# A change to a kernel

A Trainium2 kernel in raw Bass. Each change is traced through the code before it is run; then its result is given, and at the end why.

## The inputs

From the reference program:

~~~python
D_MODEL = 1024
BATCH = 1
SEQ = 1024
DEPTH = 1
HEAD_DIM = 64
MIX_WIDTH = D_MODEL
NSA_HEADS = (MIX_WIDTH // 2) // HEAD_DIM
NSA_KV_GROUPS = 2
NSA_GROUP_SIZE = NSA_HEADS // NSA_KV_GROUPS
NSA_WIDTH = NSA_HEADS * HEAD_DIM
NSA_KV_WIDTH = NSA_KV_GROUPS * HEAD_DIM
CMP_BLOCK = 32
CMP_STRIDE = 16
CMP_HIDDEN = 256
SEL_BLOCK = 64
SEL_TOPK = 16
SEL_FORCE = 1e4
WINDOW = 512
Q_BLOCK = 128
RWKV_HEADS = (MIX_WIDTH - NSA_WIDTH) // HEAD_DIM
RWKV_WIDTH = RWKV_HEADS * HEAD_DIM
DECAY_LORA = 64
AAA_LORA = 64
GATE_LORA = 128
RWKV_GN_EPS = 64e-5
D_FF = 2816
MEM_TOKENS = 256
MEM_HEADS = 4
MEM_HEAD_DIM = D_MODEL // MEM_HEADS
ROPE_THETA = 10000.0
NORM_EPS = 1e-6
NEG_INF = -1e30
NSA_SPLITS = (NSA_WIDTH,) + (NSA_KV_WIDTH,) * 6 + (3 * NSA_HEADS,)
RWKV_SPLITS = (RWKV_WIDTH,) * 3 + (DECAY_LORA, AAA_LORA, GATE_LORA)
NSA_COLS = sum(NSA_SPLITS)
RWKV_COLS = sum(RWKV_SPLITS)
IN_COLS = NSA_COLS + RWKV_COLS
kernel_name = 'hybrid_nsa_rwkv7_macaron_block'
~~~

The reference program's inputs, by name, type and shape:

~~~text
x: float32 [1, 1024, 1024]
mem: float32 [1, 256, 1024]
ffn1_pre_g: float32 [1, 1024]
ffn1_w_gate: float32 [1, 1024, 2816]
ffn1_w_up: float32 [1, 1024, 2816]
ffn1_w_down: float32 [1, 2816, 1024]
ffn1_post_g: float32 [1, 1024]
mix_pre_g: float32 [1, 1024]
w_in: float32 [1, 1024, 3096]
cmp_pe_k: float32 [1, 32, 64]
cmp_w1_k: float32 [1, 2048, 256]
cmp_w2_k: float32 [1, 256, 64]
cmp_pe_v: float32 [1, 32, 64]
cmp_w1_v: float32 [1, 2048, 256]
cmp_w2_v: float32 [1, 256, 64]
nsa_out_g: float32 [1, 512]
rwkv_mu: float32 [1, 1792]
rwkv_w0: float32 [1, 512]
rwkv_w2: float32 [1, 64, 512]
rwkv_a0: float32 [1, 512]
rwkv_a2: float32 [1, 64, 512]
rwkv_g2: float32 [1, 128, 512]
rwkv_k_k: float32 [1, 512]
rwkv_k_a: float32 [1, 512]
rwkv_r_k: float32 [1, 512]
rwkv_gn_g: float32 [1, 512]
rwkv_gn_b: float32 [1, 512]
w_out: float32 [1, 1024, 1024]
mix_post_g: float32 [1, 1024]
mem_pre_g: float32 [1, 1024]
mem_kv_g: float32 [1, 1024]
mem_wq: float32 [1, 1024, 1024]
mem_wk: float32 [1, 1024, 1024]
mem_wv: float32 [1, 1024, 1024]
mem_wo: float32 [1, 1024, 1024]
mem_post_g: float32 [1, 1024]
ffn2_pre_g: float32 [1, 1024]
ffn2_w_gate: float32 [1, 1024, 2816]
ffn2_w_up: float32 [1, 1024, 2816]
ffn2_w_down: float32 [1, 2816, 1024]
ffn2_post_g: float32 [1, 1024]
~~~

## The kernel

This version passes the check below. Parts that the changes do not touch are left out, as marked.

~~~python
from contextlib import ExitStack, contextmanager, nullcontext
import numpy as np
import concourse.bass as bass
from concourse import mybir
P = 128
F32 = mybir.dt.float32
F32R = mybir.dt.float32r
ALU = mybir.AluOpType
ACT = mybir.ActivationFunctionType
AX_X = mybir.AxisListType.X
D = 1024
T = 1024
KD = D // P
TT = T // P
HALF = 512
NORM_EPS = 1e-6
GROUP_EPS = 64e-5
class Core:
# ... lines 19 to 21 left out
    def sem(self, name):
        self.taken.append(self.nc.alloc_semaphore(name=name))
# ... lines 24 to 40 left out
        numbers = sorted(s.num for s in self.taken)
# ... lines 42 to 55 left out
def same_place(nc, name, of, shape, dt, skip=0):
# ... lines 57 to 59 left out
    masks, at = {}, SBUF_TOP
# ... lines 61 to 65 left out
    tiles, at = {}, PLACE["fr_lg"]
    for name, shape, dt in (("kc", [P, 2, NB + 1], F32R), ("V0", [P, PAIRS, CH], F32), ("V1", [P, PAIRS, CH], F32), ("decay_x", [P, 2, NCH], F32),
                            ("cmp_mask", [P, TT, NB], F32), ("row_ok", [P, 1], F32)):
        tiles[name] = nc.alloc_sbuf_tensor_at(f"first_{name}", shape, dt, offset=at)
# ... lines 70 to 73 left out
    src = rv_dram[c * CH:(c + 1) * CH, :].rearrange("t (q p) -> t q p", p=P)
# ... lines 75 to 92 left out
    engine, takes, needs, lag = {}, {}, {}, {}
    def event(e, eng, us, *after_, late=HOP):
        engine[e], takes[e], needs[e], lag[e] = eng, us, [x for x in after_ if x], late
# ... lines 96 to 127 left out
        two = chunk_before(q, c, 2)
# ... lines 129 to 203 left out
def ffn_products(core, tag, w_gate, w_up, w_down, kept_dram, hi, lo, y, consts, x_in, x_out, post_gain, spare, lo_name, work_name, half_done=None, first_gain=None,
                 next_gain=None, work=None, raw=None, raw_in=None, junk=None, lead=None, ahead_in=None):
    nc = core.nc
    ident, eps = consts["ident"], consts["eps"]
    F = w_gate.shape[1]
    PAIRS = F // (2 * P)
    LAST = PAIRS - 1
    before, after = first_gain is not None, next_gain is not None
# ... lines 212 to 216 left out
    with core.stage() as ctx:
# ... lines 218 to 229 left out
        ps = psum(nc, ctx, f"{tag}_ps", [P, 8, HALF])
# ... lines 231 to 244 left out
        sums = work[:].rearrange("p s (n k f) -> p s n k f", n=2, k=4)
# ... lines 246 to 296 left out
        summed, rooted, inverted, normed, turned, hi_done, lo_done = (
            of_norm(n) for n in ("summed", "rooted", "inverted", "normed", "turned", "hi_done", "lo_done"))
        scaled, x_added = core.sem(f"{tag}_scaled"), core.sem(f"{tag}_x_added")
        block = core.block(ctx)
# ... lines 301 to 341 left out
        def mm_through(q, chunk, half=1):
# ... lines 343 to 370 left out
        def result(row, col, half):
            return y[:, 4 * (1 - row) + 2 * half:4 * (1 - row) + 2 * half + 2, col * HALF:(col + 1) * HALF]
        def flat(t, n):
            return t.rearrange("p a n -> p (a n)")[:, 0:n]
# ... lines 375 to 402 left out
        def _(sp):
# ... lines 404 to 426 left out
            def keep(i, e):
# ... lines 428 to 430 left out
                else:
                    sp.wait_ge(a_sum, a_sum_at(i, {3: 2, 1: 3, 2: 4}[e]))
                    both = kept_dram[bass.ds(i * 8 * P + 2 * e * P, 2 * P), :].rearrange("(n p) t -> p n t", p=P)
# ... lines 434 to 465 left out
            def load_b(k, chunk):
# ... lines 467 to 475 left out
                dst = (early_half, late_half, last_raw, late_half)[k](chunk)
# ... lines 477 to 725 left out
        def _(dve):
# ... lines 727 to 759 left out
            def whole(dst, b):
# ... lines 761 to 841 left out
            def inverse(n, t):
# ... lines 843 to 884 left out
            if before:
                dve.wait_ge(turned[0], TT)
# ... lines 887 to 915 left out
            def weights_sum(q, chunk):
                n = tiles_of(chunk)
                early, late = early_half(chunk), late_half(chunk)
# ... lines 919 to 963 left out
            for e in plan:
# ... lines 965 to 989 left out
                elif e[0] == "half_gain":
                    dve.wait_ge(half_summed, 1)
                    nc.vector.tensor_scalar(half_stats[:, 1:2], half_stats[:, 0:1], 4.0 / D, NORM_EPS * 4, ALU.mult, ALU.add).then_inc(half_mean, 1)
                    dve.wait_ge(gains_in, 16)
                    nc.vector.tensor_tensor(y[:, TT - 1, 0:HALF], y[:, TT - 1, 0:HALF], g_post[:, half_at(0)], ALU.mult).then_inc(half_gained, 1)
                elif e[0] == "gain":
                    dve.wait_ge(formed, FORMED["C12", 3])
                    nc.vector.tensor_tensor(ps[:, 5, :], y[:, TT - 1, half_at(1)], g_post[:, half_at(1)], ALU.mult).then_inc(late_gained, 1)
                elif e[0] == "scale" and halved(e[1]):
# ... lines 999 to 1003 left out
                    for h, gained in enumerate((y[:, t, 0:HALF], ps[:, 5, :])):
                        nc.vector.scalar_tensor_tensor(out=x_of(t)[:, half_at(h)], in0=gained, scalar=rstd, in1=x_of(t)[:, half_at(h)],
                                                       op0=ALU.mult, op1=ALU.add).then_inc(x_added, 1)
                elif e[0] == "scale":
# ... lines 1008 to 1015 left out
                    nc.vector.tensor_tensor(x_of(t), x_of(t), y[:, t, :], ALU.add).then_inc(x_added, 1)
# ... lines 1017 to 1029 left out
        def _(pe):
# ... lines 1031 to 1137 left out
            def turn(n, src, t):
# ... lines 1139 to 1147 left out
                mm.then_inc(turned[n], 1)
# ... lines 1149 to 1184 left out
def make_consts(core, ctx, ident_dram):
    nc = core.nc
    ident = sbuf(nc, ctx, "ident", [P, P])
    eps = sbuf(nc, ctx, "eps", [P, 3])
    loaded, set_ = core.sem("ident_loaded"), core.sem("eps_set")
    with nc.Block() as block:
# ... lines 1191 to 1194 left out
        def _(dve):
            nc.vector.memset(eps[:, 0:1], NORM_EPS).then_inc(set_, 1)
            nc.vector.memset(eps[:, 1:2], GROUP_EPS).then_inc(set_, 1)
            nc.vector.memset(eps[:, 2:3], NORM_EPS * 4).then_inc(set_, 1)
# ... lines 1199 to 1225 left out
CH = 64
NCH = T // CH
PAIRS = 4
# ... lines 1229 to 1232 left out
LEVELS = 5
# ... lines 1234 to 1241 left out
    return [blocks[m:m + 2] for m in range(0, len(blocks), 2)]
def places(blocks):
# ... lines 1244 to 1257 stand in the diff
ISSUE = 0.61
def steps_through(s):
# ... lines 1260 to 1267 left out
def in_order(engine, takes, needs, lag=None, tiling=None):
    lag = lag or {}
    users = {e: [] for e in needs}
    for e, before in needs.items():
# ... lines 1272 to 1290 left out
        at, eng = min((max(free[g], min(r.values())), g) for g, r in ready.items() if r)
# ... lines 1292 to 1311 left out
def joint_plan():
    engine, takes, needs = {}, {}, {}
    def event(e, eng, us, *after):
        engine[e], takes[e], needs[e] = eng, us, [x for x in after if x]
# ... lines 1316 to 1327 left out
    for n, (u, f) in enumerate(FILLS):
        m = len(turns(u)[f])
        event(("bank", n), "pe", 0.109 * len(places(turns(u)[f])), ("scale", last_step(u, f)), last_step(u, f) % 4 == 3 and ("window", last_step(u, f)), n and ("copy", n - 1))
        event(("copy", n), "act" if n % 2 else "dve", (0.14 if n % 2 else 0.12) + (0.112 if n % 2 else 0.14) * len(places(turns(u)[f])), ("bank", n), n >= 2 and ("values", n - 2))
        event(("values", n), "pe", 0.215 * m, ("copy", n), n and ("values", n - 1),
              f == 0 and u and ("finish", u - 1), f == 0 and u and u % PAIRS == 0 and ("tile_ms", u // PAIRS - 1))
        if n + 1 == FIRST_FILL[u + 1]:
            i = u // PAIRS
            event(("finish", u), "act", 0.7, ("values", n), u % PAIRS == 0 and i and ("tile", i - 1))
# ... lines 1337 to 1341 left out
                event(("tile_inv", i), "dve", 0.9, ("tile_ms", i))
    for c in range(NCH):
# ... lines 1344 to 1364 stand in the diff
    event(("mix_o",), "dve", 1.9, ("root_o",))
    for step in range(3):
        event(("mix_y", step), "dve", 1.3, ("mix_y", step - 1) if step else ("root_y", 0))
# ... lines 1368 to 1376 stand in the diff
    return hi[:, 2:5, :].rearrange("p r t -> p (r t)").rearrange("p (g b x) -> p g b x", g=2, b=TT)
def queries_of(ring, n):
# ... lines 1379 to 1385 left out
def crossed(c):
    return c % 2 == 1
OP_LOADS = (12, 10)
def load_pairs(sp, dst, src, exchange, sem):
    for r in range(2) if exchange else ():
        sp.dma_start(dst[rows_of(r)], src[rows_of(1 - r)]).then_inc(sem, 16)
    if not exchange:
        sp.dma_start(dst, src).then_inc(sem, 16)
def load_op(sp, c, which, ops, ops_dram, ops_in):
    (AR, B, K), j = chunk_ops(ops), c % 2
    dst = (AR[j][:, :, 0, :], B[j], K[j], AR[j][:, :, 1, :])[which]
    src = ops_dram[which].rearrange("(q p) t -> p q t", p=P)[:, :, c * CH:(c + 1) * CH]
# ... lines 1398 to 1404 left out
        src = ops_dram[which].rearrange("(q p) t -> p q t", p=P)[:, 2:4, c * CH:(c + 1) * CH]
        load_pairs(sp, ARx[c % 2][:, :, w, :], src, not crossed(c), ops_in[c % 2])
def across_of(hi):
    part = hi[:, 7, :].bitcast(F32).rearrange("p (j x) -> p j x", j=2)
# ... lines 1409 to 1411 left out
        src = rot[g % 2 * 4 * DH:(g % 2 + 1) * 4 * DH, g // 2 * P:(g // 2 + 1) * P].rearrange("(h d) t -> d h t", d=DH)
# ... lines 1413 to 1415 left out
    src = rot[4 * P:4 * P + 2 * DH, :].rearrange("(g d) t -> d g t", d=DH)
    sp.dma_start(hi[w * CH:(w + 1) * CH, 0:2, :].bitcast(F32), src).then_inc(keys_in, 16)
    for g in range(2):
        src = rot[5 * P + g * DH:5 * P + (g + 1) * DH, :].rearrange("d (b x) -> d b x", x=P)
        sp.dma_start(window_keys(hi)[w * CH:(w + 1) * CH, g, :, 0:P].bitcast(F32), src).then_inc(keys_in, 16)
FIRST_W_AT = 178912
def attend_and_recur(core, tag, rot_hi, rot_lo, kc_hi_dram, kc_lo_dram, v_tok, vc_dram, gates,
# ... lines 1423 to 1425 left out
    ident, eps = consts["ident"], consts["eps"]
# ... lines 1427 to 1429 left out
    with core.stage() as ctx:
# ... lines 1431 to 1440 left out
        kc, V, decay_x, cmp_mask, row_ok = first["kc"], [first["V0"], first["V1"]], first["decay_x"], first["cmp_mask"], first["row_ok"]
        vw = sbuf(nc, ctx, f"{tag}_vw", [P, TT, P])
        gate = sbuf(nc, ctx, f"{tag}_gate", [P, 1])
        bias = sbuf(nc, ctx, f"{tag}_bias", [P, 8, 2])
# ... lines 1445 to 1455 left out
        (AR, B, K), ARx = chunk_ops(ops), across_of(hi)
        GB, L = two("GB", 4, CH), two("L", CH)
        LTm = [sbuf(nc, ctx, f"{tag}_LTm{j}", [P, LEVELS, PAIRS, CH]) for j in range(2)]
        GK, AX = two("GK", 2, CH), two("AX", 2, CH)
        T0, YT = two("T0", CH), two("YT", 2, CH)
        WU, GR, M = two("WU", 2, CH), two("GR", 2, CH), two("M", CH)
        ysq = two("ysq", CH)
        mean_pair = sbuf(nc, ctx, f"{tag}_mean_pair", [P, P])
        mean_all = sbuf(nc, ctx, f"{tag}_mean_all", [P, P])
        ring = [hi[:, 5, :], hi[:, 6, :], sbuf(nc, ctx, f"{tag}_third_q", [P, T], F32R)[:]]
        ps = [psum(nc, ctx, f"{tag}_ps{j}", [P, 2, HALF]) for j in range(2)]
# ... lines 1467 to 1470 left out
        means_in, window_in, table_in = (core.sem(f"{tag}_{n}_in") for n in ("means", "window", "table"))
# ... lines 1472 to 1488 left out
        products = core.sems(f"{tag}_products", 2)
        by_dve = core.sems(f"{tag}_by_dve", 2)
        by_act = core.sems(f"{tag}_by_act", 2)
        by_pool = core.sems(f"{tag}_by_pool", 2)
        state = core.sem(f"{tag}_state")
        var_inverted = core.sem(f"{tag}_var_inverted")
        mix_rooted, mix_step, mix_set = (core.sem(f"{tag}_{n}") for n in ("mix_rooted", "mix_step", "mix_set"))
        raw01 = early_parts(early)[1]
        gate0, bonus0 = (early_parts(early)[0][:, n, :].rearrange("p (q t) -> p q t", q=PAIRS) for n in range(2))
        block = core.block(ctx)
# ... lines 1499 to 1509 stand in the diff
            return ps[j][:].rearrange("p b (x c) -> p b x c", x=2)[:, :, :, at * CH:at * CH + width]
        def by_bank(tile):
            return tile.rearrange("p (b x) c -> p b x c", b=2)
        def both(tile):
            return tile.rearrange("p (b x) w c -> p b x (w c)", b=2)
# ... lines 1515 to 1522 stand in the diff
            return slice(c * CH, (c + 1) * CH)
        def rows(h):
            return slice(h * CH, (h + 1) * CH)
        def of_tile(i):
            return slice(i * P, (i + 1) * P)
        @block.sync
        def _(sp):
            begin(sp)
            for dst, src in ((vs, v_tok[0]), (vw, v_tok[1])):
                sp.dma_start(dst[:], src.rearrange("(t p) c -> p t c", p=P)).then_inc(values_in, 16)
# ... lines 1533 to 1535 left out
            for dst, name, loaded in ((mean_pair, "mean_pair", means_in), (mean_all, "mean_all", means_in), (window, "mask_window", window_in)):
                sp.dma_start(dst[:], a[name]).then_inc(loaded, 16)
            load_queries(sp, 2, ring, rot_hi, rot_lo, q_in)
            for e in plan:
# ... lines 1540 to 1557 stand in the diff
            u, k = s // 4, s % 4
            i = u // PAIRS
            n = i + 1 if k < 2 else min(i + 1, 5)
            return u, k, i, n * P, (sel if k < 2 else win)[:, u % 2, k % 2, :]
        @block.gpsimd
        def _(pool):
            nc.gpsimd.memset(M[0][:], 0.0).then_inc(zeroed, 1)
# ... lines 1565 to 1576 left out
            def levels(c):
                j = c % 2
                for lv in range(1, LEVELS):
                    op(j, LTm[j][:, lv], GB[j][:, :, 0, :], over_pairs(m_lev[:, lv, :]), ALU.mult)
# ... lines 1581 to 1587 stand in the diff
                    u, _, i, cols, _ = step_of(s)
                    pool.wait_ge(weighted, s // 2 + min(u, PAIRS) + (2 if i == 0 else 1))
# ... lines 1590 to 1592 left out
                if e[0] == "fold":
                    u = e[1]
                    pool.wait_ge(o_read, 2 * u + 2)
                    if u % PAIRS > 1:
                        pool.wait_ge(folded, u // PAIRS * (PAIRS - 1) + u % PAIRS - 1)
# ... lines 1598 to 1604 stand in the diff
                    op(j, T0[j][:], T0[j][:], over_pairs(eye[:]), ALU.add)
                    if c == 0:
                        pool.wait_ge(decay_in, 32)
                        nc.gpsimd.tensor_copy(end_decay[:, 2:4, 0:NCH:2], decay_x[:, :, 0:NCH:2]).then_inc(decay_set, 1)
        @block.tensor
        def _(pe):
# ... lines 1611 to 1651 left out
            def values(n):
# ... lines 1653 to 1661 left out
                for m, (br, blk, col) in enumerate(blocks):
                    for h in range(2):
                        val = (vc[:, h, rows(g)], vs[:, blk, rows(g)], vw[:, blk, rows(g)])[br]
                        mm = nc.tensor.matmul(o_ps[rows(h), u % 2, :], val, probT[:, n % 2, 2 * m + (h if br else 0), :],
                                              start=(f == 0 and m == 0), stop=(br == 0))
                mm.then_inc(summed, 1)
            def tile_sum(i):
                pe.wait_ge(folded, (PAIRS - 1) * (i + 1))
                if i == 0:
                    pe.wait_ge(means_in, 32)
                mm = nc.tensor.matmul(o_ps[:, 2 + i % 2, :], mean_all[:], o_sq[:, 0, :], start=True, stop=True)
                mm.then_inc(tile_summed, 1)
# ... lines 1674 to 1768 stand in the diff
                elif e[0] == "bank":
                    turn_probs(e[1])
                elif e[0] == "values":
                    values(e[1])
                elif e[0] == "tile":
                    tile_sum(e[1])
                elif e[0] == "rw":
# ... lines 1776 to 1783 left out
        def _(act):
            def exps(s):
# ... lines 1786 to 1789 left out
                if k >= 2:
                    at = cmp[:, u % 2, k % 2, 0:NB]
                    nc.scalar.activation(at, at, ACT.Exp, bias=bias[:, s % 8, 0:1], scale=-1.0,
                                         accum_out=den[:, s % 8, 0:1]).then_inc(exped, 1)
            def finish(u):
# ... lines 1795 to 1799 left out
                nc.scalar.activation(o_sq[:, pair, :], o_ps[:, u % 2, :], ACT.Square).then_inc(o_read, 1)
            def tile_mean(i):
                act.wait_ge(tile_summed, i + 1)
                if i == 0:
# ... lines 1804 to 1835 stand in the diff
                if e[0] == "exp":
# ... lines 1837 to 1841 left out
                elif e[0] == "tile_ms":
# ... lines 1843 to 1855 stand in the diff
                    else:
                        act.wait_ge(mix_step, 3)
                        nc.scalar.copy(hi[:, PAIRS:KD, 0:QW], yT[:, :, 0:QW])
# ... lines 1859 to 1861 left out
                elif e[0] == "root_y":
                    part = y_var[:, :, e[1] * QW:(e[1] + 1) * QW]
                    act.wait_ge(var_inverted, 4 * (e[1] + 1))
                    nc.scalar.activation(part, part, ACT.Sqrt).then_inc(mix_rooted, 1)
        @block.vector
        def _(dve):
            def bias_of(s):
# ... lines 1869 to 1875 left out
                nc.vector.tensor_tensor_reduce(slot[:, 0:cols], s_ps[:, from_:from_ + cols], mask, -SCALE, FAR, ALU.add,
                                               ALU.min, bias[:, s % 8, 1:2]).then_inc(biased, 1)
                if k >= 2:
                    nc.vector.tensor_tensor_reduce(cmp[:, u % 2, k % 2, 0:NB], s_ps[:, CMP_COL:CMP_COL + NB], cmp_mask[:, i, :], -SCALE, FAR, ALU.add,
                                                   ALU.min, bias[:, s % 8, 0:1]).then_inc(biased, 1)
            def scale(s):
# ... lines 1882 to 1889 left out
                before = s // 2 + min(u, PAIRS)
                dve.wait_ge(weighted, before + 1)
                if i == 0 and k == 3:
                    nc.vector.tensor_tensor(coef[:, both_heads, 0:1], coef[:, both_heads, 0:1], row_ok[:].unsqueeze(1).broadcast_to([P, 2, 1]),
                                            ALU.mult).then_inc(weighted, 1)
                    dve.wait_ge(weighted, before + 2)
# ... lines 1896 to 1901 left out
            def recur(c, name):
                j = c % 2
                dve.wait_ge(products[j], through(pn, c, name))
# ... lines 1905 to 1920 stand in the diff
                    if c == 0:
                        dve.wait_ge(eye_in, 16)
                    op(by_bank(GR[j][:, :, 0, :]), result(j, 0), by_bank(AR[j][:, :, 1, :]), ALU.add)
# ... lines 1924 to 1930 stand in the diff
                                            ALU.mult).then_inc(state, 1)
            for e in plan:
# ... lines 1933 to 1950 left out
                elif e[0] == "early_w":
                    m = e[1]
                    dve.wait_ge(slab_in[m], 16)
                    dve.wait_ge(products[(NCH - 1) % 2], through(pn, NCH - 1, f"yt{LEVELS - 1}"))
# ... lines 1955 to 1961 left out
                elif e[0] == "mix_y":
                    part, step = yT[:, :, 0:QW], e[1]
# ... lines 1964 to 1969 left out
                    other, how = ((y_var[:, :, 0:QW], ALU.mult), (gate0, ALU.mult), (bonus0, ALU.add))[step]
                    nc.vector.tensor_tensor(part, part, other, how).then_inc(mix_step, 1)
                elif e[0] == "out_of" and e[2] in TO_DVE:
# ... lines 1973 to 1979 stand in the diff
def front_chunks():
# ... lines 1981 to 1984 left out
    for kind, n, chunk in [("cmp", 0, 4), ("cmp", 1, 5), ("rot", 0, 6), ("mixers", 0, 10), ("rot", 1, 8), ("val", 0, 7), ("rot", 2, 0), ("val", 1, 9),
                           ("rot", 3, 1), ("rot", 4, 2), ("rot", 5, 3)]:
# ... lines 1987 to 2001 left out
    engine, takes, needs, lag = {}, {}, {}, {}
    at = {kind: c for c, kind in enumerate(KINDS)}
    def event(e, eng, us, *after, late=HOP):
        engine[e], takes[e], needs[e], lag[e] = eng, us, [x for x in after if x], late
# ... lines 2006 to 2118 left out
def project_and_prepare(core, tag, a, hi, lo, consts, gates, end_decay, rot_hi, rot_lo, v_tok, rv_tok, kc_hi_out, kc_lo_out, vc_out,
# ... lines 2120 to 2123 left out
    at = {kind: c for c, kind in enumerate(KINDS)}
# ... lines 2125 to 2127 left out
    with core.stage() as ctx:
# ... lines 2129 to 2197 left out
        block = core.block(ctx)
# ... lines 2199 to 2232 left out
        def _(sp):
# ... lines 2234 to 2301 left out
            for e in plan:
# ... lines 2303 to 2339 left out
                elif e[0] == "store_v":
# ... lines 2341 to 2345 left out
                    dst = rv_tok[:, n * P:(n + 1) * P] if n < PAIRS else v_tok[n - PAIRS]
                    sp.dma_start(dst.rearrange("(t p) c -> p t c", p=P), vt[:, n % 2]).then_inc(v_stored[n % 2], 16)
# ... lines 2348 to 2413 left out
        def _(pe):
# ... lines 2415 to 2433 left out
            def mem_product(c):
# ... lines 2435 to 2440 left out
                out, rows = dense_ps[:, b, 0:2 * P], slice(0, 2 * P)
# ... lines 2442 to 2545 left out
        def _(act):
# ... lines 2547 to 2572 left out
            for e in plan:
# ... lines 2574 to 2637 left out
                elif e[0] == "dec":
# ... lines 2639 to 2645 left out
                    for n, (plane, sign) in enumerate(((0, 1.0), (0, -1.0), (1, 1.0))):
                        done = wide_read if n == 2 else exped
# ... lines 2648 to 2871 left out
    same = n[:, None] // CH == n[None, :] // CH
# ... lines 2873 to 2891 left out
QW = T // QUARTERS
MH, MD, MT = 4, 256, 256
HIGH_FIRST = 2
def tail_plan():
    engine, takes, needs, lag = {}, {}, {}, {}
    def event(e, eng, us, *after, late=HOP):
        engine[e], takes[e], needs[e], lag[e] = eng, us, [x for x in after if x], late
# ... lines 2899 to 2914 left out
        for part, source in enumerate((("mix_o", n), ("mix_y", n, 2))):
# ... lines 2916 to 2987 left out
        before = s >= 4 and i == 0 and ("values", (s - 4) // 16, (s - 4) // 4 % 4 * 2 + 1)
# ... lines 2989 to 3002 left out
    ident, eps = consts["ident"], consts["eps"]
# ... lines 3004 to 3015 left out
        top, bias, den, rden = (small[:, n, :] for n in range(4))
# ... lines 3017 to 3024 left out
        rows = arena[:, 2:4, :]
# ... lines 3026 to 3048 left out
        turned, hi_done, lo_done = s("turned"), s("hi_done"), s("lo_done")
        scored, topped, biased, exped, inverted, scaled = (s(n) for n in ("scored", "topped", "biased", "exped", "inverted", "scaled"))
        flipped, copied, valued, o_hi, o_lo = (s(n) for n in ("flipped", "copied", "valued", "o_hi", "o_lo"))
        block = core.block(ctx)
# ... lines 3053 to 3061 left out
        def y_of(r, t):
            return y[:, (4 if r == 0 else 0) + t % 4, :]
# ... lines 3064 to 3433 left out
    x0, mem, dst = f["x"], f["mem"], out[0]
# ... lines 3435 to 3446 left out
    core = Core(nc)
# ... lines 3448 to 3543 left out
~~~

## The check

Each version is built for the chip and then run in the instruction-level simulator with its race detector on. The run must end, and the outputs must be finite and agree with the reference within bounds. A version can fail by a data race, a semaphore race, a deadlock, NaN or inf, wrong values, a read of memory that it has not written, or a refusal by the build. The simulator fills memory that was never written with NaN and refuses most reads of bytes that still belong to an earlier tile. The race detector takes semaphore waits and drains, with what follows from them, as order. Queue order serves between TensorE's matmuls and transposes, except in the row-tile case below; on another engine it does not order a compute instruction's write after an earlier compute instruction's read, whatever the distance. It also counts as data races, when nothing orders them, two engines on one PSUM bank and 32-partition quadrant, reads included; two matmuls from different row tiles of one tiling mode into one bank and quadrant; and two Pool instructions in which different Q7 cores both read or both write the same 16 partitions, the cores being counted from each operand's start partition. A wait on an engine's compute instruction covers its earlier compute instructions. Most reads of SBUF or PSUM bytes last written under another tensor's name are refused, padding included.

## Change 1, to the kernel above

~~~diff
--- before.py
+++ after.py
@@ -1244,14 +1244,13 @@
     return [(m, h, 2 * m + h) for m, (br, _, _) in enumerate(blocks) for h in range(2 if br else 1)]
 FILLS = [(u, f) for u in range(UNITS) for f in range(len(turns(u)))]
 FIRST_FILL = [FILLS.index((u, 0)) for u in range(UNITS)] + [len(FILLS)]
-PRODUCTS = ["gram_b", "gram_k", "turn_bk", "ax", *[f"{w}{lv}" for lv in range(LEVELS) for w in ("yt", "t") if (w, lv) != ("t", LEVELS - 1)],
-            "tf", "wu", "gr", "s", "out", "var"]
-TO_DVE = {"gram_b", "gram_k", "gr", "s", "tf", *[f"t{lv}" for lv in range(LEVELS - 1)]}
+PRODUCTS = ["gram", "key", *[f"{w}{lv}" for lv in range(LEVELS) for w in ("yt", "t") if (w, lv) != ("t", LEVELS - 1)],
+            "tf", "wu", "gr", "so"]
+TO_DVE = {"gram", "key", "gr", "so", "tf", *[f"t{lv}" for lv in range(LEVELS - 1)]}
 STRAIGHT = {"tf", "gr"}
-ON_PE = {"gram_b": 0.7, "tf": 0.47, "gr": 0.93, "s": 0.7, "out": 0.7, "var": 0.33, **{f"t{lv}": 0.235 for lv in range(LEVELS - 1)}}
-OUT_OF = {"gram_b": 1.1, "gram_k": 0.7, "tf": 0.42, "gr": 0.84, "s": 0.43, "out": 0.75, "var": 0.47,
+ON_PE = {"gram": 0.7, "key": 0.93, "yt0": 0.93, "tf": 0.47, "gr": 0.93, "so": 1.4, "var": 0.35, **{f"t{lv}": 0.235 for lv in range(LEVELS - 1)}}
+OUT_OF = {"gram": 1.1, "key": 0.7, "yt0": 1.17, "tf": 0.42, "gr": 0.84, "so": 0.43, "var": 0.47,
           **{f"t{lv}": 0.42 for lv in range(LEVELS - 1)}}
-WIDE = {"gram_b", "gram_k", "wu", "gr"}
 HOP = 0.2
 NEAR = 0.1
 OVERLAP = {"dve": 0.86, "act": 0.86}
@@ -1344,21 +1343,26 @@
         for n, name in enumerate(PRODUCTS):
             def out_of(x, chunk=c):
                 return chunk >= 0 and ("out_of", chunk, x)
-            before = {"gram_b": [out_of("var", c - 2)],
-                      "yt0": [out_of("ax"), ("masked", c)],
+            joins = name == ("tf" if crossed(c) else "yt1") and c >= 2
+            before = {"gram": [c >= 2 and ("y", c - 2)],
+                      "yt0": [("turned", c), ("masked", c)],
                       "yt1": [out_of("t0"), ("levels", c)],
-                      "s": [out_of("gr"), out_of("s", c - 1)],
-                      "var": [("square", c)]}.get(name, [n and out_of(PRODUCTS[n - 1])])
-            event(("rw", c, name), "pe", ON_PE.get(name, 0.47), *before)
-            event(("out_of", c, name), "dve" if name in TO_DVE else "act", OUT_OF.get(name, 0.58), ("rw", c, name),
-                  name == "s" and c and ("rw", c - 1, "out"))
-            if name == "gram_b":
+                      "so": [out_of("gr"), out_of("so", c - 1)]}.get(name, [n and out_of(PRODUCTS[n - 1])])
+            event(("rw", c, name), "pe", ON_PE.get(name, 0.47) + (0.47 if crossed(c) else 0.24) * joins, *before)
+            event(("out_of", c, name), "dve" if name in TO_DVE else "act", OUT_OF.get(name, 0.58) + (0.47 if joins else 0.0), ("rw", c, name))
+            if name == "gram":
                 event(("masked", c), "pool", 2.4, out_of(name))
-                event(("levels", c), "pool", 3.1, ("masked", c), *([("masked", 1), ("out_of", 1, "gram_k"), c and ("levels", 0)] if c < 2 else []))
-            if name == "out":
-                event(("square", c), "act", 0.4, out_of(name))
-            if name == "var":
-                event(("inverse", c), "dve", 1.7, out_of(name))
+                event(("levels", c), "pool", 3.1, ("masked", c), *([("masked", 1), ("out_of", 1, "key"), c and ("levels", 0)] if c < 2 else []))
+            if name == "key":
+                event(("turned", c), "act", 0.58, out_of(name))
+            if name == "so":
+                event(("y", c), "act", 1.15, out_of(name))
+            if joins:
+                event(("inverse", c - 2), "dve", 1.7, out_of(name))
+        if c >= NCH - 2:
+            event(("rw", c, "var"), "pe", ON_PE["var"], ("y", c))
+            event(("out_of", c, "var"), "act", OUT_OF["var"], ("rw", c, "var"))
+            event(("inverse", c), "dve", 1.7, ("out_of", c, "var"))
     event(("root_o",), "act", 1.8, ("exp", 4 * UNITS - 1), ("tile_inv", 1))
     for n in range(3):
         event(("root_y", n), "act", 1.2, ("root_y", n - 1) if n else ("root_o",), ("inverse", 4 * n + 3))
@@ -1368,9 +1372,9 @@
     for part in range(2):
         event(("early_hi", part), "act", 0.0, ("mix_y", 2) if part else ("mix_o",), ("exp", 4 * UNITS - 1),
               ("out_of", NCH - 1, "wu"), ("early_hi", 0) if part else ("root_y", 2))
-        event(("early_w", part), "dve", 0.0, ("out_of", NCH - 1, "s" if part else "gr"), part and ("early_w", 0))
+        event(("early_w", part), "dve", 0.0, ("out_of", NCH - 1, "so" if part else "gr"), part and ("early_w", 0))
     def tiling(e):
-        return e[0] == "values" and "columns" or e[0] == "rw" and (e[2] != "var" or not crossed(e[1])) and "corners" or "whole"
+        return {"values": "columns", "rw": "corners"}.get(e[0], "whole")
     takes = {e: us * OVERLAP.get(engine[e], 1.0) for e, us in takes.items()}
     return in_order(engine, takes, needs, dict.fromkeys(needs, NEAR), tiling)
 def window_keys(hi):
@@ -1499,11 +1503,21 @@
         def numbered(names):
             return {name: k + 1 for k, name in enumerate(names)}
         pn = numbered(PRODUCTS)
-        dn = numbered(["gram_b", "gram_l", "gram_k", *[f"t{lv}" for lv in range(LEVELS - 1)], "tf", "gr_r", "gr"])
-        an = numbered(["turn_bk", "ax", *[f"yt{lv}" for lv in range(LEVELS)], "wu", "out", "square", "var"])
+        dn = [numbered(["gram_b", "gram_l", "gram_k", *[f"t{lv}" for lv in range(LEVELS - 1)], "tf", *(["var_before"] if j else []), "gr_r", "gr"])
+              for j in range(2)]
+        an = [numbered(["turn_bk", "yt0", "ax", "yt1", *(["var_before"] if j == 0 else []), *[f"yt{lv}" for lv in range(2, LEVELS)], "wu", "out", "square"])
+              for j in range(2)]
         gn = numbered(["one", "start", *[f"lev{lv}" for lv in range(LEVELS)]])
         def through(numbers, c, name):
             return c // 2 * len(numbers) + numbers[name]
+        def steps(numbers, c, name):
+            own = numbers[c % 2]
+            early = "var_before" in own and (c >= 2 or own[name] >= own["var_before"])
+            return c // 2 * len(own) + own[name] - early
+        def through_act(c, name):
+            return steps(an, c, name)
+        def through_dve(c, name):
+            return steps(dn, c, name)
         def over_pairs(tile):
             return tile.unsqueeze(1).broadcast_to([P, PAIRS, CH])
         def result(j, at, width=CH):
@@ -1515,8 +1529,6 @@
         def all_pairs(mask):
             n = mask.shape[-1]
             return mask.unsqueeze(1).unsqueeze(1).broadcast_to([P, 2, 2, n])
-        def features(j):
-            return ps[j][:, 0, 0:PAIRS * CH]
         def across(c, p):
             return AR[c % 2][:, p] if p < 2 else ARx[c % 2][:, p - 2]
         def chunk(c):
@@ -1540,18 +1552,16 @@
                 if e[0] == "score" and e[1] % 8 == 7 and e[1] // 8 + 3 < 2 * TT:
                     sp.wait_ge(scored, e[1] + 1)
                     load_queries(sp, e[1] // 8 + 3, ring, rot_hi, rot_lo, q_in)
-                if e[0] == "rw" and e[1] + 2 < NCH and e[2] in ("ax", "s", "out"):
+                if e[0] == "rw" and e[1] + 2 < NCH and e[2] in ("yt0", "so"):
                     c, j, name = e[1], e[1] % 2, e[2]
-                    if name == "ax":
+                    if name == "yt0":
                         sp.wait_ge(products[j], through(pn, c, name))
                         load_across(sp, c + 2, ARx, ops_dram, ops_in)
                         for which in range(3):
                             load_op(sp, c + 2, which, ops, ops_dram, ops_in)
-                    elif name == "s":
+                    else:
                         sp.wait_ge(products[j], through(pn, c, name))
                         load_op(sp, c + 2, 3, ops, ops_dram, ops_in)
-                    else:
-                        sp.wait_ge(products[j], through(pn, c, name))
                         load_v(sp, c + 2, V, rv_dram, V_in)
             lead(sp)
         def step_of(s):
@@ -1581,7 +1591,7 @@
             for e in plan:
                 if e[0] == "levels":
                     if e[1] == 0:
-                        pool.wait_ge(by_dve[1], through(dn, 1, "gram_k"))
+                        pool.wait_ge(by_dve[1], through_dve(1, "gram_k"))
                     levels(e[1])
                 if e[0] == "window":
                     s = e[1]
@@ -1598,7 +1608,7 @@
                     nc.gpsimd.tensor_tensor(o_sq[:, 0, :], o_sq[:, 0, :], o_sq[:, u % PAIRS, :], ALU.add).then_inc(folded, 1)
                 if e[0] == "masked":
                     c, j = e[1], e[1] % 2
-                    pool.wait_ge(by_dve[j], through(dn, c, "gram_l"))
+                    pool.wait_ge(by_dve[j], through_dve(c, "gram_l"))
                     op(j, T0[j][:], L[j][:], over_pairs(m_one[:]), ALU.mult)
                     op(j, LTm[j][:, 0], GB[j][:, :, 0, :], over_pairs(m_lev[:, 0, :]), ALU.mult)
                     pool.wait_ge(by_pool[j], through(gn, c, "one"))
@@ -1674,95 +1684,96 @@
             def recur(c, name):
                 j = c % 2
                 def dve(what, chunk=c):
-                    pe.wait_ge(by_dve[j], through(dn, chunk, what))
+                    pe.wait_ge(by_dve[j], through_dve(chunk, what))
                 def act(what, chunk=c):
-                    pe.wait_ge(by_act[j], through(an, chunk, what))
+                    pe.wait_ge(by_act[j], through_act(chunk, what))
                 def pool(what):
                     pe.wait_ge(by_pool[j], through(gn, c, what))
                 def at(p, r, block, width=CH):
                     return ps[j][rows(r), p // 2, (p % 2 * 4 + block) * CH:(p % 2 * 4 + block) * CH + width]
-                corners = [(p, r, 1 - r if p >= 2 and name not in STRAIGHT else r) for p in (0, 2, 1, 3) for r in range(2)]
+                def of_corners(straight):
+                    return [(p, r, 1 - r if p >= 2 and not straight else r) for p in (0, 2, 1, 3) for r in range(2)]
+                corners = of_corners(name in STRAIGHT)
                 def group(*parts):
                     for block, lhsT_of, rhs_of, width in parts:
                         for p, r, to in corners:
                             mm = nc.tensor.matmul(at(p, to, block, width), lhsT_of(p)[rows(r)], rhs_of(p)[rows(r)], start=True, stop=True)
+                    return mm
+                def done(mm):
                     mm.then_inc(products[j], 1)
+                def var_of(block):
+                    if c < 4:
+                        pe.wait_ge(means_in, 32)
+                    for p, r, to in of_corners(crossed(c)):
+                        mm = nc.tensor.matmul(at(p, to, block), mean_pair[rows(r), rows(r)], ysq[j][rows(r), p], start=True, stop=True)
+                    return mm
                 def flat(x):
                     return x.rearrange("p w c -> p (w c)")
                 def unit(p):
                     return eye[:]
-                def sum_of(*terms):
+                def sum_of(block, *terms):
                     for n in range(2):
                         for x_, (lhsT_of, rhs_of) in enumerate(terms):
                             for p, r, to in corners[4 * n:4 * n + 4]:
-                                mm = nc.tensor.matmul(at(p, to, 0), lhsT_of(p)[rows(r)], rhs_of(p)[rows(r)], start=(x_ == 0),
+                                mm = nc.tensor.matmul(at(p, to, block), lhsT_of(p)[rows(r)], rhs_of(p)[rows(r)], start=(x_ == 0),
                                                       stop=(x_ == len(terms) - 1))
-                    mm.then_inc(products[j], 1)
-                if name == "gram_b":
+                    return mm
+                if name == "gram":
                     pe.wait_ge(ops_in[j], 16 * OP_LOADS[j] * (c // 2 + 1))
                     if c >= 2:
-                        act("var", c - 2)
-                    group((0, lambda p: B[j][:, p], lambda p: flat(across(c, p)), 2 * CH),
-                          (2, lambda p: across(c, p)[:, 0, :], lambda p: B[j][:, p], CH))
-                elif name == "gram_k":
-                    dve("gram_l")
-                    group((0, lambda p: K[j][:, p], lambda p: flat(across(c, p)), 2 * CH))
-                elif name == "turn_bk":
+                        act("square", c - 2)
+                    done(group((0, lambda p: B[j][:, p], lambda p: flat(across(c, p)), 2 * CH),
+                               (2, lambda p: across(c, p)[:, 0, :], lambda p: B[j][:, p], CH)))
+                elif name == "key":
                     if c < 2:
                         pe.wait_ge(eye_in, 16)
-                    dve("gram_k")
-                    group((0, lambda p: B[j][:, p], unit, CH), (1, lambda p: K[j][:, p], unit, CH))
-                elif name == "ax":
-                    act("turn_bk")
-                    pe.wait_ge(V_in[j], (64 if crossed(c) else 32) * (c // 2 + 1))
-                    group((0, lambda p: AR[j][:, p, 0, :], unit, CH), (1, lambda p: GK[j][:, p, 0, :], lambda p: V[j][:, p], CH))
+                    dve("gram_l")
+                    done(group((0, lambda p: K[j][:, p], lambda p: flat(across(c, p)), 2 * CH),
+                               (2, lambda p: B[j][:, p], unit, CH), (3, lambda p: K[j][:, p], unit, CH)))
                 elif name[:2] == "yt":
                     lv = int(name[2:])
                     if lv == 0:
-                        act("ax")
+                        act("turn_bk")
+                        pe.wait_ge(V_in[j], (64 if crossed(c) else 32) * (c // 2 + 1))
                         pool("start")
                         pool("lev0")
                     else:
                         dve(f"t{lv - 1}")
                         pool(f"lev{lv}")
-                    group((0, lambda p: LTm[j][:, lv, p], lambda p: T0[j][:, p], CH), (1, lambda p: T0[j][:, p], unit, CH))
+                    mm = group((0, lambda p: LTm[j][:, lv, p], lambda p: T0[j][:, p], CH), (1, lambda p: T0[j][:, p], unit, CH))
+                    if lv == 0:
+                        mm = group((2, lambda p: AR[j][:, p, 0, :], unit, CH), (3, lambda p: GK[j][:, p, 0, :], lambda p: V[j][:, p], CH))
+                    if lv == 1 and c >= 2 and not crossed(c):
+                        mm = var_of(2)
+                    done(mm)
                 elif name == "tf":
                     act(f"yt{LEVELS - 1}")
-                    group((0, lambda p: YT[j][:, p, 0, :], lambda p: YT[j][:, p, 1, :], CH))
+                    mm = group((0, lambda p: YT[j][:, p, 0, :], lambda p: YT[j][:, p, 1, :], CH))
+                    done(var_of(2) if c >= 2 and crossed(c) else mm)
                 elif name[0] == "t":
-                    act(f"yt{name[1:]}")
-                    group((0, lambda p: YT[j][:, p, 1, :], lambda p: YT[j][:, p, 0, :], CH))
+                    act({"0": "ax", "1": "var_before" if c >= 2 and not crossed(c) else "yt1"}.get(name[1:], f"yt{name[1:]}"))
+                    done(group((0, lambda p: YT[j][:, p, 1, :], lambda p: YT[j][:, p, 0, :], CH)))
                 elif name == "wu":
-                    dve("tf")
-                    group((0, lambda p: YT[j][:, p, 1, :], lambda p: flat(AX[j][:, p]), 2 * CH))
+                    dve("var_before" if c >= 2 and crossed(c) else "tf")
+                    done(group((0, lambda p: YT[j][:, p, 1, :], lambda p: flat(AX[j][:, p]), 2 * CH)))
                 elif name == "gr":
                     act("wu")
-                    group((0, lambda p: WU[j][:, p, 0, :], lambda p: flat(GB[j][:, p, 1:3, :]), 2 * CH))
-                elif name == "s":
+                    done(group((0, lambda p: WU[j][:, p, 0, :], lambda p: flat(GB[j][:, p, 1:3, :]), 2 * CH)))
+                elif name == "so":
                     dve("gr")
                     if c:
                         pe.wait_ge(state, c)
                     else:
                         pe.wait_ge(zeroed, 1)
-                    sum_of((lambda p: GB[j][:, p, 3, :], lambda p: V[j][:, p]),
+                    sum_of(0, (lambda p: GB[j][:, p, 3, :], lambda p: V[j][:, p]),
                            (lambda p: GB[j][:, p, 2, :], lambda p: WU[j][:, p, 1, :]),
                            (lambda p: GR[j][:, p, 1, :], lambda p: M[j][:, p]))
-                elif name == "out":
-                    pe.wait_ge(state, c + 1)
-                    sum_of((lambda p: V[j][:, p], lambda p: GK[j][:, p, 1, :]),
-                           (lambda p: WU[j][:, p, 1, :], lambda p: GB[j][:, p, 1, :]),
-                           (lambda p: M[j][:, p], lambda p: GR[j][:, p, 0, :]))
-                elif crossed(c):
+                    done(sum_of(1, (lambda p: V[j][:, p], lambda p: GK[j][:, p, 1, :]),
+                                (lambda p: WU[j][:, p, 1, :], lambda p: GB[j][:, p, 1, :]),
+                                (lambda p: M[j][:, p], lambda p: GR[j][:, p, 0, :])))
+                else:
                     act("square")
-                    nc.tensor.matmul(features(j), mean_pair[:], ysq[j][:].rearrange("p q c -> p (q c)"),
-                                     start=True, stop=True).then_inc(products[j], 1)
-                else:
-                    if c == 0:
-                        pe.wait_ge(means_in, 32)
-                    act("square")
-                    for p, r, to in corners:
-                        mm = nc.tensor.matmul(at(p, to, 0), mean_pair[rows(r), rows(r)], ysq[j][rows(r), p], start=True, stop=True)
-                    mm.then_inc(products[j], 1)
+                    done(var_of(0))
             for e in plan:
                 if e[0] == "score":
                     score(e[1])
@@ -1804,32 +1815,38 @@
                     act.wait_ge(kv_stored, 16 * (KD + 1))
                 nc.scalar.activation(o_ms[:, of_tile(i)], o_ps[:, 2 + i % 2, :], ACT.Identity,
                                      bias=eps[:, 0:1]).then_inc(tile_ms, 1)
+            def copy_of(j, dst, src):
+                nc.scalar.copy(dst, src).then_inc(by_act[j], 1)
+            def var_into(c, block):
+                nc.scalar.activation(by_bank(y_var[:, :, chunk(c)]), result(c % 2, block), ACT.Identity, bias=eps[:, 1:2]).then_inc(by_act[c % 2], 1)
             def recur(c, name):
                 j = c % 2
-                act.wait_ge(products[j], through(pn, c, name))
-                def copy(dst, src):
-                    nc.scalar.copy(dst, src).then_inc(by_act[j], 1)
-                if name == "turn_bk":
-                    copy(both(GB[j][:, :, 2:4, :]), result(j, 0, 2 * CH))
-                elif name == "ax":
-                    copy(both(AX[j][:]), result(j, 0, 2 * CH))
-                elif name[:2] == "yt":
-                    copy(both(YT[j][:]), result(j, 0, 2 * CH))
-                elif name == "wu":
-                    copy(both(WU[j][:]), result(j, 0, 2 * CH))
-                elif name == "out":
-                    y = by_bank(yT[:, :, chunk(c)])
-                    if crossed(c):
-                        copy(y, result(j, 0))
-                    else:
-                        nc.scalar.copy(y[:, 0], result(j, 0)[:, 0])
-                        nc.scalar.copy(y[rows(0), 1], result(j, 0)[rows(1), 1])
-                        copy(y[rows(1), 1], result(j, 0)[rows(0), 1])
+                act.wait_ge(products[j], through(pn, c, "so") + 1 if name == "var" else through(pn, c, name))
+                if name == "wu":
+                    copy_of(j, both(WU[j][:]), result(j, 0, 2 * CH))
+                elif name == "var":
+                    var_into(c, 0)
                 else:
-                    var, at = y_var[:, :, chunk(c)], features(j).rearrange("p (q c) -> p q c", c=CH)
-                    if not crossed(c):
-                        var, at = by_bank(var), result(j, 0)
-                    nc.scalar.activation(var, at, ACT.Identity, bias=eps[:, 1:2]).then_inc(by_act[j], 1)
+                    copy_of(j, both(YT[j][:]), result(j, 0, 2 * CH))
+                    if name == "yt0":
+                        copy_of(j, both(AX[j][:]), result(j, 2, 2 * CH))
+                    elif name == "yt1" and c >= 2 and not crossed(c):
+                        var_into(c - 2, 2)
+            def turned(c):
+                j = c % 2
+                act.wait_ge(by_dve[j], through_dve(c, "gram_k"))
+                copy_of(j, both(GB[j][:, :, 2:4, :]), result(j, 2, 2 * CH))
+            def y_of(c):
+                j = c % 2
+                act.wait_ge(state, c + 1)
+                y, at = by_bank(yT[:, :, chunk(c)]), result(j, 1)
+                if crossed(c):
+                    copy_of(j, y, at)
+                else:
+                    nc.scalar.copy(y[:, 0], at[:, 0])
+                    nc.scalar.copy(y[rows(0), 1], at[rows(1), 1])
+                    copy_of(j, y[rows(1), 1], at[rows(0), 1])
+                nc.scalar.activation(by_bank(ysq[j][:]), at, ACT.Square).then_inc(by_act[j], 1)
             nc.scalar.activation(den[:, 7, 1:2], eps[:, 0:1], ACT.Exp).then_inc(table_in, 1)
             act.wait_ge(table_in, 1)
             for e in plan:
@@ -1843,13 +1860,13 @@
                     tile_mean(e[1])
                 elif e[0] == "out_of" and e[2] not in TO_DVE:
                     recur(e[1], e[2])
-                elif e[0] == "square":
-                    c, j = e[1], e[1] % 2
-                    act.wait_ge(products[j], through(pn, c, "out"))
-                    nc.scalar.activation(by_bank(ysq[j][:]), result(j, 0), ACT.Square).then_inc(by_act[j], 1)
+                elif e[0] == "turned":
+                    turned(e[1])
+                elif e[0] == "y":
+                    y_of(e[1])
                 elif e[0] == "early_hi":
                     act.wait_ge(scored, 4 * UNITS)
-                    act.wait_ge(products[(NCH - 1) % 2], through(pn, NCH - 1, "gram_k"))
+                    act.wait_ge(products[(NCH - 1) % 2], through(pn, NCH - 1, "key"))
                     if e[1] == 0:
                         act.wait_ge(mix_set, PAIRS)
                         nc.scalar.copy(hi[:, 0:PAIRS, 0:QW], oT[:, :, 0:QW])
@@ -1905,16 +1922,18 @@
                 def op(out, in0, in1, how):
                     nc.vector.tensor_tensor(out, in0, in1, how).then_inc(by_dve[j], 1)
                 gram_mask = all_pairs(m_gram[:].rearrange("p w c -> p (w c)"))
-                if name == "gram_b":
+                if name == "gram":
                     if c == 0:
                         dve.wait_ge(gram_in, 16)
                         dve.wait_ge(low_in, 16)
                     op(both(GB[j][:, :, 0:2, :]), result(j, 0, 2 * CH), gram_mask, ALU.mult)
                     op(by_bank(L[j][:]), result(j, 2), all_pairs(m_low[:]), ALU.mult)
-                elif name == "gram_k":
+                elif name == "key":
                     op(both(GK[j][:]), result(j, 0, 2 * CH), gram_mask, ALU.mult)
                 elif name == "tf":
                     op(by_bank(YT[j][:, :, 1, :]), result(j, 0), by_bank(YT[j][:, :, 1, :]), ALU.add)
+                    if c >= 2 and crossed(c):
+                        nc.vector.tensor_scalar(by_bank(y_var[:, :, chunk(c - 2)]), result(j, 2), GROUP_EPS, None, ALU.add).then_inc(by_dve[j], 1)
                 elif name[0] == "t":
                     op(by_bank(T0[j][:]), result(j, 0), by_bank(T0[j][:]), ALU.add)
                 elif name == "gr":
@@ -1924,7 +1943,7 @@
                     op(by_bank(GR[j][:, :, 1, :]), result(j, 1), all_pairs(eye[:]), ALU.add)
                 else:
                     if c:
-                        dve.wait_ge(products[1 - j], through(pn, c - 1, "out"))
+                        dve.wait_ge(products[1 - j], through(pn, c - 1, "so"))
                     else:
                         dve.wait_ge(decay_set, 1)
                     nc.vector.tensor_tensor(by_bank(M[1 - j][:]), result(j, 0), by_bank(end_decay[:, :, c:c + 1].broadcast_to([P, PAIRS, CH])),
@@ -1973,7 +1992,10 @@
                     recur(e[1], e[2])
                 elif e[0] == "inverse" and e[1] < NCH - 1:
                     c, j = e[1], e[1] % 2
-                    dve.wait_ge(by_act[j], through(an, c, "var"))
+                    if c + 2 < NCH and crossed(c):
+                        dve.wait_ge(by_dve[j], through_dve(c + 2, "var_before"))
+                    else:
+                        dve.wait_ge(by_act[j], through_act(c + 2, "var_before") if c + 2 < NCH else through_act(c, "square") + 1)
                     nc.vector.reciprocal(y_var[:, :, chunk(c)], y_var[:, :, chunk(c)]).then_inc(var_inverted, 1)
 MIXED, PROJECTED, CHUNKS = 14, 25, 41
 SLOTS = (1, 0, 2, 3, 4, 5, 6, 7, 1, 0, 2, 3, 4, 5, 6, 7)
~~~

### Trace

1. The hunks, in order.
   - `PRODUCTS` shrinks from 19 to 15 names: `gram`, `key`, nine yt/t steps, `tf`, `wu`, `gr`, `so`.
   - The plan gains `turned`, `y` and delayed `inverse`, with `var` left only for c = 14 and 15.
   - `dn` and `an` become per-parity tables, counted by `steps`.
   - `features` goes.
   - SP reloads hang on `yt0` and `so`.
   - Pool waits are renumbered.
   - The PE merges products into blocks 0..3 of `ps[j]`.
   - ACT gets `turned` and `y_of`; `early_hi` waits on `key`.
   - DVE takes the odd-chunk variance.
   - `inverse` waits on new counts.

2. Counts on `by_act`. Even table: turn_bk 1, yt0 2, ax 3, yt1 4, var_before 5, yt2..yt4 6..8, wu 9, out 10, square 11. Chunk 0 skips var_before, so it posts 10, and `steps` gives square 11-1 = 10. For c = 2, turn_bk is 11+1-1 = 11, the next increment. For c = 14 square is 77+11-1 = 87, and the extra var makes 88, matching `through_act(c, "square") + 1`. The odd table has ten names and no var_before; c = 15 square is 80 and var is 81. In code, `yt0` posts YT then AX, and `y_of` posts one copy and then the square, so names and posts agree.

3. Counts on `by_dve`. The odd table has tf 8, var_before 9, gr_r 10, gr 11. For c = 1, gr is 10; for c = 3, gram_b is 11+1-1 = 11. The even table has ten names. DVE posts tf and then var_before under the same condition, `c >= 2 and crossed(c)`. Pool's `through_dve(1, "gram_k")` is 3. All consistent.

4. `products`: each name ends in one `done`. The `yt0` branch overwrites `mm` and signals once; `tf` signals either the var matmul or the group. The final var is the through-`so` count plus 1, which ACT awaits. No later chunk uses that parity, so the extra unit shifts nothing.

5. Do ACT and DVE meet on the banks of `ps[j]`? After `key`, DVE reads blocks 0-1, and ACT reads blocks 2-3 only after `act.wait_ge(by_dve[j], through_dve(c, "gram_k"))`. The PE's `yt0` then waits `act("turn_bk")`, which covers both readers. After `so`, DVE reads block 0 and posts `state`; ACT reads block 1 after `act.wait_ge(state, c + 1)`. The next `gram` waits `act("square", c - 2)`, which follows that state wait. Both shared phases are ordered.

6. The new tail reads. Even c = 2: ACT copies YT, then `var_into(0, 2)` reads block 2; `t1` waits `var_before`. Odd c = 3: DVE reads block 0 and then block 2, and `wu` waits DVE `var_before`. `t0` waits `ax`, not merely yt0. Hence no PE write overtakes a second reader. In chunks 0 and 1 the waits fall back to yt1 and tf.

7. Different row tiles into one bank and quadrant? Bank 0 always has `to = r`. Bank 1 has `1 - r` unless straight. Var joins yt1 only on even chunks, with `of_corners(False)`, and yt1 is not in `STRAIGHT`. It joins tf only on odd chunks, with `of_corners(True)`, and tf is straight. The two parts of `so` share one mapping, and so do those of `key` and `yt0`. Between a straight and a crossed phase there is always a wait on ACT or DVE that covers the earlier products. The collision rule is respected.

8. Accumulation bits in `so`. The Trainium skill's PSUM page says a first matmul clears bits over the whole bank in its quadrants. `sum_of` finishes pairs 0 and 2, one in each bank, through all three terms before starting pairs 1 and 3. Block 1 starts after block 0 is finished. No open group loses its bits, and finished data stays.

9. Does dropping the old `out` wait on `state` c+1 lose an operand? The out terms read M[j], made by the state step of chunk c-1; `so` waits `state` c, or `zeroed` at 0. The write of M[1-j] at c waits `through(pn, c - 1, "so")`, covering both kinds of reads by the earlier chunk.

10. `ysq[j]`: `gram` of c waits square of c-2 on the same PE queue ahead of `var_of`. The next overwrite is `y_of(c)`, after state c+1, hence after `so(c)` and the earlier var matmuls. `means_in` is awaited at c = 2 and 3 through `c < 4`. The K = 64 form for odd chunks replaces a whole matmul; the even chunks already used those diagonal blocks, and the visible mask `same` equates rows by `// CH`. Straight placement matches the plain copy of odd y.

11. Operand reloads. SP reloads AR part 0, B, K and ARx after `yt0`, their last reader now that ax is merged there. AR part 1 and V reload after `so`, which waited on DVE `gr`, the last reader of AR part 1, and itself last reads V. The PE's V wait moved into `yt0` with the V matmul. The load counts in `OP_LOADS` are unaffected.

12. Other buffers: GK is written before gram_k posts, and `yt0` reaches it through turn_bk. GB parts 2-3 are rewritten only after `key`, itself behind square of c-2. `early_hi` overwrites hi plane 7 after `key` of 15, the last reader of ARx. DVE's add of `GROUP_EPS` reads one PSUM input into SBUF and `inverse` waits its count, so the same-engine read is guarded.

13. Could `inverse` leave chunk order, so `var_inverted` 4 means the wrong four? Inverse(3) follows tf(5), inverse(4) follows yt1(6). Rough plan costs put tf near 16 µs and yt1 near 9 µs into a chunk of about 22 µs. Chunks 0 and 1 start close together, so chunk 6 trails 5 by well over the 7 µs needed for order. This is an estimate, since `in_order` is only partly printed, and it points to ascending order.

14. Deadlock: each new wait has a plan edge: turned after key, yt0 after turned and masked, gram after y(c-2), y after so, inverse after the joined read. `levels(0)` needs key(1), which depends on nothing from levels(0). The queues can follow the plan. Where chunk 15 is inverted and how `early_w` places its slab are left out; the verdict does not rest on them.

15. No fault was reached. The riskiest new access is the variance read beside tf or yt1, closed by `dve("var_before" if c >= 2 and crossed(c) else "tf")` and its ACT twin in `t1`. The inverse order is the remaining doubt. The forecast is that the version will pass.

Verdict before the run: it passes the check (chance of passing: 82 in 100).

### Result

The version passed the check. It also gave the right result on a Trainium2 chip.

## Why change 1 passed

A near version failed with a data race:

~~~text
PsumBankConflict: PSUM bank conflict (core 0): PE WRITE(ar_ps1) and the earlier PE WRITE(ar_ps1) both use PSUM bank 7, partitions 0-31, and nothing orders them: the earlier instruction is PE instruction #5714 and engine PE is only synchronized with PE instructions through #5671. PSUM collision: two Tensor Engine matmuls from different row tiles (stationary operands at SBUF partitions 64 and 0, tiling mode 64x64) write the same PSUM bank quadrant (partitions 0-63 and 0-63) without ordering. The PE array runs different row tiles of one tiling mode concurrently; on trn2 this is NRT error 1004 (PSUM_COLLISION) at 4 or more fp32 columns per matmul and silently wrong sums at 1-2 columns.
[cut]
~~~

From that version to this one (the hunks that bear on the fault; 4 others are left out):

~~~diff
--- before.py
+++ after.py
@@ -1504,13 +1504,19 @@
             return {name: k + 1 for k, name in enumerate(names)}
         pn = numbered(PRODUCTS)
-        dn = numbered(["gram_b", "gram_l", "gram_k", *[f"t{lv}" for lv in range(LEVELS - 1)], "tf", "gr_r", "gr"])
-        an = numbered(["turn_bk", "yt0", "ax", "yt1", "var_before", *[f"yt{lv}" for lv in range(2, LEVELS)], "wu", "out", "square"])
+        dn = [numbered(["gram_b", "gram_l", "gram_k", *[f"t{lv}" for lv in range(LEVELS - 1)], "tf", *(["var_before"] if j else []), "gr_r", "gr"])
+              for j in range(2)]
+        an = [numbered(["turn_bk", "yt0", "ax", "yt1", *(["var_before"] if j == 0 else []), *[f"yt{lv}" for lv in range(2, LEVELS)], "wu", "out", "square"])
+              for j in range(2)]
         gn = numbered(["one", "start", *[f"lev{lv}" for lv in range(LEVELS)]])
         def through(numbers, c, name):
             return c // 2 * len(numbers) + numbers[name]
+        def steps(numbers, c, name):
+            own = numbers[c % 2]
+            early = "var_before" in own and (c >= 2 or own[name] >= own["var_before"])
+            return c // 2 * len(own) + own[name] - early
         def through_act(c, name):
-            return through(an, c, name) - (c >= 2 or an[name] >= an["var_before"])
-        def var_done(c):
-            return through_act(c + 2, "var_before") if c + 2 < NCH else through_act(c, "square") + 1
+            return steps(an, c, name)
+        def through_dve(c, name):
+            return steps(dn, c, name)
         def over_pairs(tile):
             return tile.unsqueeze(1).broadcast_to([P, PAIRS, CH])
@@ -1738,15 +1744,16 @@
                     if lv == 0:
                         mm = group((2, lambda p: AR[j][:, p, 0, :], unit, CH), (3, lambda p: GK[j][:, p, 0, :], lambda p: V[j][:, p], CH))
-                    if lv == 1 and c >= 2:
+                    if lv == 1 and c >= 2 and not crossed(c):
                         mm = var_of(2)
                     done(mm)
                 elif name == "tf":
                     act(f"yt{LEVELS - 1}")
-                    done(group((0, lambda p: YT[j][:, p, 0, :], lambda p: YT[j][:, p, 1, :], CH)))
+                    mm = group((0, lambda p: YT[j][:, p, 0, :], lambda p: YT[j][:, p, 1, :], CH))
+                    done(var_of(2) if c >= 2 and crossed(c) else mm)
                 elif name[0] == "t":
-                    act({"0": "ax", "1": "var_before" if c >= 2 else "yt1"}.get(name[1:], f"yt{name[1:]}"))
+                    act({"0": "ax", "1": "var_before" if c >= 2 and not crossed(c) else "yt1"}.get(name[1:], f"yt{name[1:]}"))
                     done(group((0, lambda p: YT[j][:, p, 1, :], lambda p: YT[j][:, p, 0, :], CH)))
                 elif name == "wu":
-                    dve("tf")
+                    dve("var_before" if c >= 2 and crossed(c) else "tf")
                     done(group((0, lambda p: YT[j][:, p, 1, :], lambda p: flat(AX[j][:, p]), 2 * CH)))
                 elif name == "gr":
@@ -1824,9 +1831,9 @@
                     if name == "yt0":
                         copy_of(j, both(AX[j][:]), result(j, 2, 2 * CH))
-                    elif name == "yt1" and c >= 2:
+                    elif name == "yt1" and c >= 2 and not crossed(c):
                         var_into(c - 2, 2)
             def turned(c):
                 j = c % 2
-                act.wait_ge(by_dve[j], through(dn, c, "gram_k"))
+                act.wait_ge(by_dve[j], through_dve(c, "gram_k"))
                 copy_of(j, both(GB[j][:, :, 2:4, :]), result(j, 2, 2 * CH))
             def y_of(c):
@@ -1926,4 +1933,6 @@
                 elif name == "tf":
                     op(by_bank(YT[j][:, :, 1, :]), result(j, 0), by_bank(YT[j][:, :, 1, :]), ALU.add)
+                    if c >= 2 and crossed(c):
+                        nc.vector.tensor_scalar(by_bank(y_var[:, :, chunk(c - 2)]), result(j, 2), GROUP_EPS, None, ALU.add).then_inc(by_dve[j], 1)
                 elif name[0] == "t":
                     op(by_bank(T0[j][:]), result(j, 0), by_bank(T0[j][:]), ALU.add)
@@ -1984,5 +1993,8 @@
                 elif e[0] == "inverse" and e[1] < NCH - 1:
                     c, j = e[1], e[1] % 2
-                    dve.wait_ge(by_act[j], var_done(c))
+                    if c + 2 < NCH and crossed(c):
+                        dve.wait_ge(by_dve[j], through_dve(c + 2, "var_before"))
+                    else:
+                        dve.wait_ge(by_act[j], through_act(c + 2, "var_before") if c + 2 < NCH else through_act(c, "square") + 1)
                     nc.vector.reciprocal(y_var[:, :, chunk(c)], y_var[:, :, chunk(c)]).then_inc(var_inverted, 1)
 MIXED, PROJECTED, CHUNKS = 14, 25, 41
~~~

Odd chunks were the easiest place to break. `var_of` uses `of_corners(crossed(c))`, so their variance goes straight, row half r to output half r. `yt1` is not in `STRAIGHT`: in the second bank (p 2 and 3) it sends r to `1 - r`.

The near version joined the variance to `yt1` on every chunk from 2. On odd chunks, `yt1` wrote output partitions 0-63 of that bank from rows at 64. The variance then wrote them from rows at 0, with no wait between that covers the `yt1` matmuls. The message names `ar_ps1`, stationary partitions 64 and 0, tiling 64x64, both outputs at 0-63. The likely pair is a `yt1` matmul with p 2 or 3 and r = 1, against the variance's p = 2, r = 0.

This version closes it with `if lv == 1 and c >= 2 and not crossed(c):` and, after the straight `tf` group, `done(var_of(2) if c >= 2 and crossed(c) else mm)`. DVE then drains block 2, and `wu`, crossed again, waits `dve("var_before" if c >= 2 and crossed(c) else "tf")`.

The deciding rule is in the message and the Trainium skill's PSUM page: different row tiles of one tiling mode may not write one bank and quadrant unordered.

The trace in hindsight. The forecast was right. Step 7 decided it: it matched the variance's corner mapping to its host on each parity, which is exactly what the near version got wrong. Step 6 supplies the waits that drain block 2. The counts recompute: 19 names to 15; `by_act` 10 for chunk 0, 11 at c = 2, 87 and 88 at c = 14, 80 and 81 at c = 15; `by_dve` 10 at c = 1 and 11 at c = 3. One clause of step 11 is false: `yt0` is the last reader of AR part 0 alone, while B, K and ARx are last read in `key`, as step 12 says of ARx; the reload is still safe, because `yt0` comes after `key`. Step 13 rested on rough costs and a partly printed `in_order`; step 10 leaned on `same`, whose use is not printed. The pass settles both doubts for the emitted order and this check's inputs.

To carry over. When matmuls are merged into one product without a wait between, check for each parity that both send the same row half to the same output half in every shared PSUM bank, and that the next product with another mapping waits for the reader of the added block.
